# A change to a kernel

A Trainium2 kernel in Tile. Each change is traced through the code before it is run; then its result is given, and at the end why.

## The inputs

From the reference program:

~~~python
D_MODEL = 2048
BATCH = 1
SEQ = 256
DEPTH = 1
PLE_DIM = 256
EPS = 1e-6
SSM_HEAD_DIM = 64
SSM_INNER = D_MODEL
SSM_HEADS = SSM_INNER // SSM_HEAD_DIM
SSM_GROUPS = 4
SSM_STATE = 128
SSM_CONV = 4
SSM_CHUNK = 128
SSM_HPG = SSM_HEADS // SSM_GROUPS
SSM_CONV_CH = SSM_INNER + 2 * SSM_GROUPS * SSM_STATE
ATT_HEAD_DIM = 64
ATT_HEADS = D_MODEL // ATT_HEAD_DIM
ATT_KV_HEADS = ATT_HEADS // 4
ATT_REP = ATT_HEADS // ATT_KV_HEADS
ATT_INNER = ATT_HEADS * ATT_HEAD_DIM
ATT_KV_DIM = ATT_KV_HEADS * ATT_HEAD_DIM
WINDOW = 128
ROPE_THETA = 500000.0
ROPE_DIM = ATT_HEAD_DIM // 4
MIX_WIDTH = SSM_INNER + ATT_INNER
IN_WIDTH = SSM_INNER + SSM_CONV_CH + SSM_HEADS + ATT_INNER + 2 * ATT_KV_DIM
D_FF = 256 * ((8 * D_MODEL // 3 + 255) // 256)
FFN_CONV = 3
kernel_name = 'hymba_ssd_swa_convffn_ple'
~~~

The reference program's inputs, by name, type and shape:

~~~text
x: float32 [1, 256, 2048]
p: float32 [1, 1, 256, 256]
positions: int32 [1, 256]
attn_norm_g: float32 [1, 2048]
w_in: float32 [1, 2048, 8224]
conv_w: float32 [1, 4, 3072]
conv_b: float32 [1, 3072]
dt_bias: float32 [1, 32]
a_log: float32 [1, 32]
d_skip: float32 [1, 32]
ssm_norm_g: float32 [1, 2048]
q_norm_g: float32 [1, 64]
k_norm_g: float32 [1, 64]
sinks: float32 [1, 32]
w_out: float32 [1, 4096, 2048]
ffn_norm_g: float32 [1, 2048]
w_up: float32 [1, 2048, 11264]
ffn_conv_w: float32 [1, 3, 11264]
ffn_conv_b: float32 [1, 11264]
w_down: float32 [1, 5632, 2048]
ple_norm_g: float32 [1, 2048]
w_ple_gate: float32 [1, 2048, 2048]
w_ple_proj: float32 [1, 256, 2048]
ple_post_g: float32 [1, 2048]
~~~

## The kernel

This version passes the check below. Parts that the changes do not touch are left out, as marked.

~~~python
import math
from contextlib import ExitStack
from fractions import Fraction
import numpy as np
import concourse.bass as bass
import concourse.tile as tile
from concourse import mybir
from concourse._compat import with_exitstack
F32 = mybir.dt.float32
F32R = mybir.dt.float32r
I32 = mybir.dt.int32
U16 = mybir.dt.uint16
AF = mybir.ActivationFunctionType
ALU = mybir.AluOpType
AX = mybir.AxisListType
PSUM = bass.MemoryType.PSUM
P = 128
T = 256
NB = T // P
D = 2048
KT = D // P
EPS = 1e-6
NC = 512
KG = 4
KW = 2
WB = 4
WR = 7
LINE = 512
HD = 64
ROPE = 16
HALF = ROPE // 2
THETA = 500000.0
NEG = -3.0e38
DFF = 5632
NPAIR = DFF // NC
SEGS = [2, 2, 2, 2, 2, 1]
PI = Fraction("3.14159265358979323846264338327950288419716939937510582097494459230781640628620899")
ROUND = 12582912.0
def _parts(value, *bits):
    out = []
    for n in bits:
        head = Fraction(round(value * 2**n), 2**n)
        out.append(float(head))
        value -= head
    return out + [float(np.float32(float(value)))]
def _turns(value):
    t = value / (2 * PI)
    return _parts(t - round(t), 13, 26)
@with_exitstack
def hybrid_layer(
# ... lines 51 to 53 left out
    xT,
    pT,
    pos,
    gains,
    ssm_cw,
    ffn_cw,
    rows,
    ppg,
    w_in,
    w_dt,
    w_out,
    w_up,
    w_down,
    w_pg,
    w_pe,
    out,
):
    nc = tc.nc
    V, S, G, PE = nc.vector, nc.scalar, nc.gpsimd, nc.tensor
    lead = ctx.enter_context(tc.tile_pool(name="lead", bufs=1)).tile([P, 480], F32, tag="lead", name="lead")
    wp = ctx.enter_context(tc.tile_pool(name="wp", bufs=WB))
    act = ctx.enter_context(tc.tile_pool(name="act", bufs=1))
    const = ctx.enter_context(tc.tile_pool(name="const", bufs=1))
    small = ctx.enter_context(tc.tile_pool(name="small", bufs=2))
    ps_acc = ctx.enter_context(tc.tile_pool(name="ps_acc", bufs=2, space=PSUM))
    ps_tr = ctx.enter_context(tc.tile_pool(name="ps_tr", bufs=2, space=PSUM))
    ms_ = ExitStack()
    ps_ms = ms_.enter_context(tc.tile_pool(name="ps_ms", bufs=2, space=PSUM))
    uid = [0]
    def nm(s):
        uid[0] += 1
        return f"{s}_{uid[0]}"
    sizes = {}
    def sb(pool, shape, tag, dt=F32, bufs=None):
        kw = {} if bufs is None else {"bufs": bufs}
        size = math.prod(shape[1:]) * (2 if dt in (mybir.dt.bfloat16, U16) else 4)
        tags = sizes.setdefault(pool.id, {})
        tags[tag] = max(tags.get(tag, 0), -(-size // 32) * 32 * (bufs or pool.bufs))
        return pool.tile(shape, dt, tag=tag, name=nm(tag), **kw)
    def fill(pool):
        n = -sum(sizes[pool.id].values()) % LINE
        if n:
            G.memset(sb(pool, [P, n // 4], "fill", bufs=1), 0.0)
    def acc_pair():
        return [ps_acc.tile([P, NC], F32, tag=f"acc{b}", name=nm(f"acc{b}")) for b in range(NB)]
    def tr_tile():
        return ps_tr.tile([P, NC], F32, tag="tr", name=nm("tr"))
    def ms_tile():
        return ps_ms.tile([P, NC], F32, tag="ms", name=nm("ms"))
    hp = ctx.enter_context(tc.tile_pool(name="hp", bufs=1))
    hres = [sb(hp, [P, D], f"h{b}") for b in range(NB)]
    mix = ExitStack()
    yp_ = mix.enter_context(tc.tile_pool(name="yp", bufs=3))
    xin_ = ExitStack()
    xin = xin_.enter_context(tc.tile_pool(name="xin", bufs=1))
    gn = sb(const, [P, 4 * KT], "gains")
    nc.scalar.dma_start(gn, gains)
    def load_first(k, pieces=1):
        xt = sb(xin, [P, T], "xt", bufs=6)
        nc.sync.dma_start(xt, xT[:, k, :])
        w = sb(wp, [P, KW, NC], "w", bufs=WR)
        n = KW // pieces
        for c in range(0, KW, n):
            cs = slice(c, c + n)
            nc.sync.dma_start(w[:, cs, :], w_in[cs, k // KW, :, (k % KW) * NC : (k % KW + 1) * NC].rearrange("c p n -> p c n"))
        return w, xt
    first = [load_first(0, KW), load_first(1, KW)]
    ps = ms_tile()
    one = nc.const_aps.tensor(1.0, [P, NC], mybir.dt.bfloat16)
    for _ in range(13):
        PE.matmul(ps, lhsT=one[:, :P], rhs=one, start=True, stop=True)
    ident = sb(const, [P, P], "ident")
    V.memset(ident, 1.0)
    G.affine_select(out=ident, in_=ident, compare_op=ALU.is_equal, fill=0.0, base=0, pattern=[[-1, P]], channel_multiplier=1)
    triu = sb(const, [P, P], "triu")
    sel = sb(const, [64, 32], "sel")
    V.tensor_tensor(out=sel, in0=ident[:64, :32], in1=ident[:64, 32:64], op=ALU.add)
    V.memset(triu, 1.0)
    G.affine_select(out=triu, in_=triu, compare_op=ALU.is_ge, fill=0.0, base=0, pattern=[[1, P]], channel_multiplier=-1)
    band = sb(const, [P, 2 * P], "band")
    V.memset(band, 0.0)
    G.affine_select(out=band[:, :P], in_=band[:, :P], compare_op=ALU.is_gt, fill=NEG, base=0, pattern=[[1, P]], channel_multiplier=-1)
    G.affine_select(out=band[:, P:], in_=band[:, P:], compare_op=ALU.is_ge, fill=NEG, base=0, pattern=[[-1, P]], channel_multiplier=1)
    nhalf = sb(const, [P, 16], "nhalf")
    V.memset(nhalf, -0.5)
    G.memset(lead, 0.0)
    junk = sb(const, [P, 1], "junk")
    S.copy(junk, nhalf[:, :1])
    scw = sb(const, [P, 24 * 5], "scw")
    rw = sb(const, [P, 256], "rows")
    dtb, alog, dsk, sink = (rw[:, i * 32 : (i + 1) * 32] for i in range(4))
    qg, kg_ = rw[:, 128:192], rw[:, 192:256]
    g_attn, g_ffn, g_ple, g_ssm = (gn[:, i * KT : (i + 1) * KT] for i in range(4))
    posi = sb(const, [P, NB], "posi", I32)
    def rstd(ss, n, cols, tag):
        t = sb(small, [P, cols], "rs_t")
        V.tensor_scalar(t, ss, 1.0 / n, EPS, op0=ALU.mult, op1=ALU.add)
        r = sb(small, [P, cols], tag)
        G.tensor_tensor(out=r, in0=t, in1=nhalf[:, :cols], op=ALU.pow)
        return r
    def split(src, hi, lo, scale=None):
        if scale is None:
            S.copy(hi, src)
            V.tensor_tensor(out=lo, in0=src, in1=hi.bitcast(F32), op=ALU.subtract)
        else:
            S.activation(out=hi, in_=src, func=AF.Copy, scale=scale)
            V.scalar_tensor_tensor(out=lo, in0=src, scalar=scale, in1=hi.bitcast(F32), op0=ALU.mult, op1=ALU.subtract)
    def load_w(src, kt=KW, pieces=1):
        w = sb(wp, [P, KW, NC], "w", bufs=WR)
        wh = sb(wp, [P, KW, NC], "wh", F32R)
        wl = sb(wp, [P, KW, NC], "wl", F32R)
        n = kt * NC // pieces
        w2, wh2, wl2 = (t.rearrange("p a b -> p (a b)") for t in (w, wh, wl))
        for i in range(pieces):
            s = slice(i * n, (i + 1) * n)
            nc.sync.dma_start(w2[:, s], src[:, s])
            split(w2[:, s], wh2[:, s], wl2[:, s])
        return wh, wl
    def products(acc, lhs, w, k0, kt, total, apart=False, halves=False, whole=None):
        wh, wl = w
        order = [(i, b) for i in range(kt) for b in range(NB)]
        if apart:
            order.sort(key=lambda ib: ib[1])
        if halves:
            order = order[:kt]
        for i, b in order:
            k = k0 + i
            hi, lo = lhs(k, b)
            PE.matmul(acc[b], lhsT=hi, rhs=wh[:, i, :], start=(k == 0), stop=False)
            PE.matmul(acc[b], lhsT=hi, rhs=wl[:, i, :], start=False, stop=False)
            PE.matmul(acc[b], lhsT=lo, rhs=wh[:, i, :], start=False, stop=(k == total - 1 or (b == NB - 1 and k + 1 == whole)))
        if halves:
            b = NB - 1
            for c in range(0, NC, NC // 2):
                cs = slice(c, c + NC // 2)
                for i in range(kt):
                    hi, lo = lhs(k0 + i, b)
                    for left, right in ((hi, wh), (hi, wl), (lo, wh)):
                        PE.matmul(
                            acc[b][:, cs],
                            lhsT=left,
                            rhs=right[:, i, cs],
                            start=False,
                            stop=True,
                            skip_group_check=True,
                        )
    def gemm(acc, lhs, srcs, halves=False):
        for s, src in enumerate(srcs):
            last = s == len(srcs) - 1
            total = len(srcs) * KW
            products(acc, lhs, load_w(src), s * KW, KW, total, last, last and halves, total - KW if halves else None)
    class Lhs:
        def __init__(self, pool, kt, tag):
            self.t = [
                (sb(pool, [P, KG, T], f"{tag}h{g}", F32R), sb(pool, [P, KG, T], f"{tag}l{g}", F32R))
                for g in range((kt + KG - 1) // KG)
            ]
        def part(self, k):
            h, l = self.t[k // KG]
            return h[:, k % KG, :], l[:, k % KG, :]
        def __call__(self, k, b):
            h, l = self.part(k)
            return h[:, b * P : (b + 1) * P], l[:, b * P : (b + 1) * P]
    def transpose_split(src, lhs, k0, gain=None):
        for half in range(2):
            tr = tr_tile().rearrange("p (a t) -> p a t", a=2)
            for i in range(2):
                f = half * 2 + i
                for b in range(NB):
                    PE.transpose(tr[:, i, b * P : (b + 1) * P], src[b][:, f * P : (f + 1) * P], ident)
            k = k0 + half * 2
            if gain is None:
                h, l = lhs.t[k // KG]
                j = k % KG
                split(tr, h[:, j : j + 2, :], l[:, j : j + 2, :])
            else:
                for i in range(2):
                    h, l = lhs.part(k + i)
                    split(tr[:, i, :], h, l, gain[:, k + i : k + i + 1])
    def conv_tile(ps, dst, taps, bias):
        n = len(taps)
        S.activation(out=dst, in_=ps, func=AF.Identity, scale=taps[n - 1], bias=bias)
        for s in range(1, n):
            V.scalar_tensor_tensor(
                out=dst[:, s:], in0=ps[:, : T - s], scalar=taps[n - 1 - s], in1=dst[:, s:], op0=ALU.mult, op1=ALU.add
            )
    def conv_chunk(src, dst, cw, ntap, c0):
        for half in range(2):
            tr = tr_tile().rearrange("p (a t) -> p a t", a=2)
            for i in range(2):
                f = half * 2 + i
                for b in range(NB):
                    PE.transpose(tr[:, i, b * P : (b + 1) * P], src[b][:, f * P : (f + 1) * P], ident)
            for i in range(2):
                f = half * 2 + i
                w = cw[:, (c0 + f) * (ntap + 1) : (c0 + f + 1) * (ntap + 1)]
                conv_tile(tr[:, i, :], dst[:, f, :], [w[:, j : j + 1] for j in range(ntap)], w[:, ntap : ntap + 1])
    def bc(a, n):
        return a.unsqueeze(2).to_broadcast([P, a.shape[1], n])
    def v3(a, m):
        return a.rearrange("p (a b) -> p a b", a=m)
    aT = Lhs(act, KT, "a")
    ssx = sb(small, [P, NB], "ssx", bufs=1)
    rx = sb(const, [P, NB], "rx")
    dtT = sb(small, [64, T], "hsq")
    acc_b, acc_c = acc_pair(), acc_pair()
    with xin_:
# ... lines 261 to 263 left out
        def first_products(k, c):
            wh, wl = parts[k]
            acc = (acc_b, acc_c)[c]
            for part, wt in enumerate((wh, wh, wl)):
                for b in range(NB):
                    PE.matmul(acc[b], lhsT=aT(k, b)[part % 2], rhs=wt[:, c, :], start=(k == 0 and not part), stop=(k == KT - 1 and part == 2))
        dt_ps = ms_tile()
        def dt_products(k):
            hi, lo = aT.part(k)
            PE.matmul(dt_ps[:64, :T], lhsT=dhl[:, k, :], rhs=hi, start=(k == 0), stop=False, skip_group_check=True)
            PE.matmul(dt_ps[:32, :T], lhsT=dhl[:, k, :32], rhs=lo, start=False, stop=(k == KT - 1), skip_group_check=True)
        by_hand = ExitStack()
        by_hand.enter_context(tc.manual_schedule(engines={PE.engine}))
        for k in range(KT):
# ... lines 278 to 284 left out
            wh = sb(wp, [P, KW, NC], "wh", F32R)
            wl = sb(wp, [P, KW, NC], "wl", F32R)
# ... lines 287 to 304 left out
            if k in (11, 12, 13):
                for i in range(4 * k - 44, 4 * k - 40):
                    dt_products(i)
        for c in range(KW):
            for k in (KT - 2, KT - 1):
                first_products(k, c)
        for k in range(KT - 4, KT):
            dt_products(k)
        by_hand.close()
        rx_ = rstd(ssx, D, NB, "rx_")
        V.tensor_copy(rx, rx_)
    def in_chunk(c):
        acc = acc_pair()
        gemm(acc, aT, [w_in[c, g] for g in range(KT // KW)])
        return acc
    def evac_scaled(acc, pool, tag, bufs=None):
        res = []
        for b in range(NB):
            t = sb(pool, [P, NC], f"{tag}{b}", bufs=bufs)
            S.activation(out=t, in_=acc[b], func=AF.Copy, scale=rx[:, b : b + 1])
            res.append(t)
        return res
    def add_to_h(acc, n):
        for b in range(NB):
            hs = hres[b][:, n * NC : (n + 1) * NC]
            V.tensor_tensor(out=hs, in0=hs, in1=acc[b], op=ALU.add)
    def next_lhs(lhs, ss, n, gain):
        for b in range(NB):
            sq = sb(small, [P, NC], "hsq")
            S.activation(out=sq, in_=hres[b][:, n * NC : (n + 1) * NC], func=AF.Square, accum_out=ss[:, b, n : n + 1])
        transpose_split([hres[b][:, n * NC : (n + 1) * NC] for b in range(NB)], lhs, 4 * n, gain)
    def finish_rstd(ss, tag):
        s1 = sb(small, [P, NB], "s1")
        V.tensor_reduce(out=s1, in_=ss, axis=AX.X, op=ALU.add)
        return rstd(s1, D, NB, tag)
    def project(lhs, w, i0, ni, after=None):
        for n in range(4):
            acc = acc_pair()
            gemm(acc, lhs, [w[i, n] for i in range(i0 * KG // KW, (i0 + ni) * KG // KW)])
            add_to_h(acc, n)
            if after:
                after(n)
    held = {}
    with tc.tile_pool(name="ssd", bufs=1) as sp, tc.tile_pool(name="dram", bufs=1, space=bass.MemoryType.DRAM) as dp:
        BT = sb(sp, [P, 4, T], "BT")
        CT = sb(sp, [P, 4, T], "CT")
        for c, (acc, dst, tag) in enumerate(((acc_b, BT, "ct"), (acc_c, CT, "Xd"))):
            t = evac_scaled(acc, sp, tag, 1)
            if c == 0:
                S.copy(dtT, dt_ps[:64, :T])
            conv_chunk(t, dst, scw, 4, 16 + 4 * c)
            S.activation(out=dst, in_=dst, func=AF.Silu)
        tr = tr_tile()
        for b in range(NB):
            PE.matmul(tr[:, b * 32 : (b + 1) * 32], lhsT=dtT[:, b * P : (b + 1) * P], rhs=sel, start=True, stop=True)
        u = sb(sp, [P, 4, NB, 8], "dt_u")
        for b in range(NB):
# ... lines 362 to 369 left out
        V.scalar_tensor_tensor(out=e, in0=u, scalar=-1.0, in1=u, op0=ALU.mult, op1=ALU.min)
        S.activation(out=e, in_=e, func=AF.Exp)
        V.tensor_scalar_add(e1, e, 1.0)
        S.activation(out=l1, in_=e1, func=AF.Ln)
        V.scalar_tensor_tensor(out=e, in0=e1, scalar=-1.0, in1=e, op0=ALU.add, op1=ALU.subtract)
        V.reciprocal(e1, e1)
        V.tensor_tensor(out=e, in0=e, in1=e1, op=ALU.mult)
        V.scalar_tensor_tensor(out=dt, in0=u, scalar=0.0, in1=l1, op0=ALU.max, op1=ALU.add)
        V.tensor_tensor(out=dt, in0=dt, in1=e, op=ALU.subtract)
        dt4 = dt.rearrange("p (g c h) -> p g c h", g=4, c=NB)
        ea = sb(sp, [P, 32], "ea")
        S.activation(out=ea, in_=alog, func=AF.Exp)
# ... lines 382 to 395 left out
        scr = dp.tile([64, P], F32, tag="scr", name="scr")
        nc.sync.dma_start(scr, acsT)
        eacs = sb(sp, [P, 64], "eacs")
        S.activation(out=eacs, in_=acs, func=AF.Exp)
# ... lines 400 to 403 left out
                seg = sb(sp, [P, 8, P], "seg", bufs=3)
# ... lines 405 to 466 left out
        def ssd_gate(g):
            acc = in_chunk(3 + 2 * g)
            zs = []
            for b in range(NB):
                z = sb(sp, [P, NC], f"z{b}")
                S.activation(out=z, in_=acc[b], func=AF.Silu, scale=rx[:, b : b + 1])
                zs.append(z)
            return zs
# ... lines 475 to 487 left out
        with tc.tile_pool(name="rope", bufs=1) as rp:
# ... lines 489 to 494 left out
            n1, n2, kk, turn, mid, low = (sb(rp, [P, NB, HALF], t) for t in ("n1", "n2", "kk", "turn", "mid", "low"))
            def nearest(dst, src, scale):
                V.tensor_scalar(dst, src, scale, ROUND, op0=ALU.mult, op1=ALU.add)
                V.tensor_scalar_sub(dst, dst, ROUND)
            def add(dst, src, c):
                V.scalar_tensor_tensor(out=dst, in0=src, scalar=c, in1=dst, op0=ALU.mult, op1=ALU.add)
            per_turn = 1.0 / (2.0 * math.pi)
# ... lines 502 to 532 left out
            V.tensor_scalar(ang, ang, 3.1415925, -3.1415925, op0=ALU.min, op1=ALU.max)
            sin_t = sb(const, [P, NB, HALF], "sin")
            S.activation(out=sin_t, in_=ang, func=AF.Sin)
            V.scalar_tensor_tensor(out=kk, in0=ang, scalar=-1.0, in1=ang, op0=ALU.mult, op1=ALU.min)
            V.tensor_scalar_add(kk, kk, math.pi / 2)
            cos_t = sb(const, [P, NB, HALF], "cos")
            S.activation(out=cos_t, in_=kk, func=AF.Sin)
        fill(const)
        for g in range(4):
            held[g] = ssd_end(g, y, zs)
            if g < 3:
                y = ssd_x(g + 1)
                zs = ssd_gate(g + 1)
            if g < 1:
                project(*held.pop(g))
    ms_.close()
    hT = Lhs(act, KT, "a")
    ssh = sb(small, [P, NB, 4], "ssh", bufs=1)
    with tc.tile_pool(name="att_s", bufs=2) as as_, tc.tile_pool(name="att", bufs=2, reuse_waits="tile") as ap_, tc.tile_pool(name="ps_sc", bufs=1, space=PSUM) as ps_sc:
        qscaled = sb(as_, [P, HD], "qgs", bufs=1)
        V.tensor_scalar_mul(qscaled, qg, HD**-0.5)
        nsink = sb(as_, [P, 32], "nsink", bufs=1)
        V.tensor_scalar_mul(nsink, sink, -1.0)
        def tables(first, second, tag):
            own, other = (sb(as_, [P, NB, ROPE], f"{tag}{i}", bufs=1) for i in range(2))
            for hs, gain in ((slice(0, HALF), first), (slice(HALF, ROPE), second)):
                for t, table in ((own, cos_t), (other, sin_t)):
                    if gain is None:
                        V.tensor_copy(t[:, :, hs], table)
                    else:
                        V.tensor_tensor(out=t[:, :, hs], in0=table, in1=gain.unsqueeze(1).to_broadcast([P, NB, HALF]), op=ALU.mult)
            V.tensor_scalar_mul(other[:, :, HALF:], other[:, :, HALF:], -1.0)
            return own, other
        qrope = tables(qscaled[:, :HALF], qscaled[:, HALF:ROPE], "qr")
        krope = tables(None, None, "kr")
        kgain = sb(as_, [P, HD], "kgs", bufs=1)
        V.tensor_copy(kgain[:, :ROPE], kg_[:, :ROPE])
        V.tensor_tensor(out=kgain[:, ROPE:], in0=kg_[:, ROPE:], in1=qscaled[:, ROPE:], op=ALU.mult)
        def norm_rope(acc, b, rope, gain=None):
            r = sb(ap_, [P, NC], "qkr")
            S.activation(out=r, in_=acc[b], func=AF.Copy, scale=rx[:, b : b + 1])
            n = sb(small, [P, NC], "hsq")
            S.activation(out=n, in_=r, func=AF.Square)
            ss = sb(as_, [P, 8], "ss8")
# ... lines 577 to 588 left out
            return r
        def flipped(dst, n, put):
            half = sb(ap_, [P, 2, n], "half", U16)
            put(half)
            flip = sb(ap_, [P, 2 * n // P, P], "flip", U16)
            nc.sync.dma_start_transpose(flip, half.rearrange("p a n -> p (a n)"))
            G.tensor_copy(dst.bitcast(U16).rearrange("p c (t a) -> p c t a", a=2), flip.rearrange("p (a c) t -> p c t a", a=2))
        def halves(t):
            return t.bitcast(U16).rearrange("p (n a) -> p a n", a=2)
        qTs = {}
        def queries(j, acc):
            qTs[j] = []
            for b in range(NB):
                n = norm_rope(acc, b, qrope)
                qT = sb(ap_, [P, 4, P], f"qT{b}")
                flipped(qT, NC, lambda half: G.tensor_copy(half, halves(n)))
                qTs[j].append(qT)
        kT = sb(ap_, [P, 8, T], "kT", bufs=1)
        def keys(acc):
            for b in range(NB):
                n = norm_rope(acc, b, krope, kgain)
                def twice(half):
                    h5 = half.rearrange("p a (h e d) -> p a h e d", h=8, e=2)
                    for e in range(2):
                        G.tensor_copy(h5[:, :, :, e, :], halves(n).rearrange("p a (h d) -> p a h d", h=8))
                flipped(kT[:, :, b * P : (b + 1) * P], 2 * NC, twice)
        v = []
        def load_v(acc):
            for b in range(NB):
                t = sb(ap_, [P, NC], f"v{b}", bufs=1)
                S.activation(out=t, in_=acc[b], func=AF.Copy, scale=rx[:, b : b + 1])
                v.append(t)
        probs = {}
        def scores(j, b, kvs):
            W = (b + 1) * P
            m = 2 * len(kvs)
            qT = qTs[j][b]
            s = sb(ap_, [P, 2 * m, W], f"s{b}", bufs=2 + b)
            sc = ps_sc.tile([P, 2, 2 * NC // (2 * W), W], F32, tag="sc", name=nm("sc"))
            for kv in kvs:
                for i in range(2):
                    for e in range(2):
                        es = slice(e * HD, (e + 1) * HD)
                        PE.matmul(
                            sc[:, e, (kv - kvs[0]) * 2 + i, :], lhsT=qT[es, kv * 2 + i, :], rhs=kT[es, 2 * j + kv, :W], start=True, stop=True
                        )
            sc = sc.rearrange("p e m w -> p (e m) w")
            V.tensor_tensor(out=s, in0=sc, in1=band[:, 2 * P - W :].unsqueeze(1).to_broadcast([P, 2 * m, W]), op=ALU.add)
            h0 = j * 8 + kvs[0] * 4
            def pairs(a):
                return a[:, h0 : h0 + 2 * m].rearrange("p (m e) -> p e m", e=2)
            nm_ = sb(as_, [P, 2 * m], "nm")
            V.tensor_reduce(out=nm_, in_=s, axis=AX.X, op=ALU.max, negate=True)
            V.tensor_tensor(out=v3(nm_, 2), in0=v3(nm_, 2), in1=pairs(nsink), op=ALU.min)
            den = sb(as_, [P, 2 * m], "den")
            for h in range(2 * m):
                S.activation(out=s[:, h, :], in_=s[:, h, :], func=AF.Exp, bias=nm_[:, h : h + 1], accum_out=den[:, h : h + 1])
            es_ = sb(as_, [P, 2 * m], "es")
            V.tensor_tensor(out=v3(es_, 2), in0=v3(nm_, 2), in1=pairs(sink), op=ALU.add)
            S.activation(out=es_, in_=es_, func=AF.Exp)
            V.tensor_tensor(out=den, in0=den, in1=es_, op=ALU.add)
            V.reciprocal(den, den)
            if b:
                for h in range(2 * m):
                    S.activation(out=s[:, h, :], in_=s[:, h, :], func=AF.Copy, scale=den[:, h : h + 1])
            else:
                V.tensor_tensor(out=s, in0=s, in1=bc(den, W), op=ALU.mult)
            p = s.rearrange("p h w -> p (h w)")
            flipped(p.rearrange("p (c t) -> p c t", t=P), 2 * m * W, lambda half: S.copy(half, halves(p)))
            for kv in kvs:
                probs[j, b, kv] = [s[:, e * m + (kv - kvs[0]) * 2 :, :][:, :2].rearrange("p h (k t) -> p h k t", t=P) for e in range(2)]
        def values(j):
            yT = Lhs(yp_, KG, "y")
            for b in range(NB):
                o = tr_tile()
                for kv in range(2):
                    pT = probs.pop((j, b, kv))
                    vs = slice((2 * j + kv) * HD, (2 * j + kv + 1) * HD)
                    for kb in range(b + 1):
                        for e in range(2):
                            PE.matmul(
                                v3(o[e * HD : (e + 1) * HD, kv * 2 * P : (kv + 1) * 2 * P], 2),
                                lhsT=v[kb][:, vs],
                                rhs=pT[e][:, :, kb, :],
                                start=(kb == 0),
                                stop=(kb == b),
                                skip_group_check=True,
                            )
                hi, lo = (t[:, :, b * P : (b + 1) * P] for t in yT.t[0])
                split(v3(o, 4), hi, lo)
            held[4 + j] = (yT, w_out, 4 + j, 1)
        def chunk(c, then):
            acc = acc_pair()
            n = KT // KW
            for s in range(n):
                products(acc, aT, load_w(w_in[c, s]), s * KW, KW, KT, s == n - 1)
                if s == n - 1:
                    then(acc)
                yield
        def output(i):
            lhs, w, i0, ni = held.pop(i)
            for n in range(4):
                acc = acc_pair()
                for s in range(2):
                    products(acc, lhs, load_w(w[i0 * 2 + s, n]), s * KW, KW, KG, s == 1)
                    if s == 1:
                        add_to_h(acc, n)
                    yield
        at = {}
        for j, first, value in ((0, (28, 31, 34), 48), (1, (43, 46, 50), 64), (2, (58, 61, 65), 79), (3, (75, 77, 80), 93)):
            for n, (b, kvs) in zip(first, ((0, (0, 1)), (1, (0,)), (1, (1,)))):
                at[n] = lambda j=j, b=b, kvs=kvs: scores(j, b, kvs)
            at[value] = lambda j=j: values(j)
        for n in range(3):
            at[98 + 2 * n] = lambda n=n: next_lhs(hT, ssh, n, g_ffn)
        def q(j):
            return chunk(12 + j, lambda acc: queries(j, acc))
        slot = 0
        with tc.manual_schedule(engines={PE.engine}):
            for part in (
                lambda: chunk(10, keys),
                lambda: q(0),
                lambda: chunk(11, load_v),
                lambda: q(1),
                lambda: output(1),
                lambda: q(2),
                lambda: output(2),
                lambda: q(3),
                *(lambda i=i: output(i) for i in range(3, 8)),
            ):
                for _ in part():
                    if slot in at:
                        at[slot]()
                    slot += 1
        fill(as_)
        next_lhs(hT, ssh, 3, g_ffn)
    rh = finish_rstd(ssh, "rh")
    mix.close()
    pp = ctx.enter_context(tc.tile_pool(name="pe", bufs=1))
    pe = [sb(pp, [P, D], f"pe{b}") for b in range(NB)]
    fcw = sb(pp, [P, 88 * 4], "fcw")
    nc.scalar.dma_start(fcw, ffn_cw)
    fill(pp)
    ph = sb(pp, [P, 2, T], "ph", F32R)
    pl = sb(pp, [P, 2, T], "pl", F32R)
    ssp = sb(small, [P, NB, 4], "ssp", bufs=1)
    pt_ = v3(pe[0][:, : 2 * T], 2)
    nc.scalar.dma_start(pt_, pT)
    split(pt_, ph, pl)
    def embed():
        def plhs(k, b):
            return ph[:, k, b * P : (b + 1) * P], pl[:, k, b * P : (b + 1) * P]
        for n in range(4):
            acc = acc_pair()
            gemm(acc, plhs, [w_pe[n, g] for g in range(2 // KW)])
            for b in range(NB):
                pc = pe[b][:, n * NC : (n + 1) * NC]
                V.tensor_copy(pc, acc[b])
                sq = sb(small, [P, NC], "hsq")
                S.activation(out=sq, in_=pc, func=AF.Square, accum_out=ssp[:, b, n : n + 1])
    with tc.tile_pool(name="ffn", bufs=2) as fp:
        def up(c):
            acc = acc_pair()
            gemm(acc, hT, [w_up[c, g] for g in range(KT // KW)])
            uc = sb(fp, [P, 4, T], "uc", bufs=1)
            for b in range(NB):
                u_ = sb(fp, [P, NC], f"u{b}", bufs=1)
                S.activation(out=u_, in_=acc[b], func=AF.Copy, scale=rh[:, b : b + 1])
                half = sb(fp, [P, 2 * NC], f"half{b}", U16, 1)
                G.tensor_copy(half.rearrange("p (a n) -> p a n", a=2), u_.bitcast(U16).rearrange("p (n a) -> p a n", a=2))
                flip = sb(fp, [P, 8, P], f"flip{b}", U16, 1)
                nc.sync.dma_start_transpose(flip, half)
                G.tensor_copy(
                    uc[:, :, b * P : (b + 1) * P].bitcast(U16).rearrange("p f (t a) -> p f t a", a=2),
                    flip.rearrange("p (a f) t -> p f t a", a=2),
                )
            cv = sb(fp, [P, 4, T], f"cv{c // NPAIR}", bufs=2 - c // NPAIR)
            for f in range(4):
                w = fcw[:, (4 * c + f) * 4 : (4 * c + f + 1) * 4]
                conv_tile(uc[:, f, :], cv[:, f, :], [w[:, j : j + 1] for j in range(3)], w[:, 3:4])
            return cv
        pair = 0
        pending = []
        ssg = sb(small, [P, NB, 4], "ssg", bufs=1)
        for s, np_ in enumerate(SEGS):
            gT = Lhs(fp, KG * np_, "g")
            for i in range(np_):
                cg = up(pair + i)
                S.activation(out=cg, in_=cg, func=AF.Silu)
                cu = up(NPAIR + pair + i)
                G.tensor_tensor(out=cg, in0=cg, in1=cu, op=ALU.mult)
                split(cg, gT.t[i][0], gT.t[i][1])
            if pending:
                project(*pending.pop())
            pending.append((gT, w_down, pair, np_))
            pair += np_
        h2T = Lhs(act, KT, "a")
        project(*pending.pop(), lambda n: next_lhs(h2T, ssg, n, g_ple))
        embed()
    rg = finish_rstd(ssg, "rg")
    with tc.tile_pool(name="ple", bufs=2) as lp:
        pgt = sb(lp, [P, D], "ppg", bufs=1)
        nc.sync.dma_start(pgt, ppg.partition_broadcast(P))
        rp_ = finish_rstd(ssp, "rp")
        for b in range(NB):
            V.scalar_tensor_tensor(out=pe[b], in0=pe[b], scalar=rp_[:, b : b + 1], in1=pgt, op0=ALU.mult, op1=ALU.mult)
        for n in range(4):
            acc = acc_pair()
            gemm(acc, h2T, [w_pg[n, g] for g in range(KT // KW)], n == 3)
            step = NC if n < 3 else NC // 2
            for b in range(NB):
                for c in range(0, NC, step):
                    ns = slice(n * NC + c, n * NC + c + step)
                    sg = sb(lp, [P, step], f"sg{step}", bufs=4)
                    S.activation(out=sg, in_=acc[b][:, c : c + step], func=AF.Sigmoid, scale=rg[:, b : b + 1])
                    V.tensor_tensor(out=sg, in0=sg, in1=pe[b][:, ns], op=ALU.mult)
                    V.tensor_tensor(out=sg, in0=sg, in1=hres[b][:, ns], op=ALU.add)
                    nc.sync.dma_start(out[b][:, ns], sg)
    fill(small)
def _cols(w, c0, n=NC):
    k = w.shape[0]
    return w[:, c0 : c0 + n].reshape(k // (KW * P), KW, P, n).transpose(0, 2, 1, 3).reshape(k // (KW * P), P, KW * n)
def _layout(a):
    o = {}
    x = a["x"].reshape(T, D)
    o["x"] = x.reshape(NB, P, D)
    o["xT"] = x.T.reshape(KT, P, T).transpose(1, 0, 2)
    o["pT"] = a["p"].reshape(T, 256).T.reshape(2, P, T).transpose(1, 0, 2)
    o["pos"] = a["positions"].reshape(NB, P).T
    def feat(v):
        return v.reshape(-1, P).T
    o["gains"] = np.concatenate([feat(a[k].reshape(-1)) for k in ("attn_norm_g", "ffn_norm_g", "ple_norm_g", "ssm_norm_g")], axis=1)
    def taps(w, b):
        wb = np.concatenate([w[0], b], axis=0)
        return wb.T.reshape(-1, P, wb.shape[0]).transpose(1, 0, 2).reshape(P, -1)
    o["ssm_cw"] = taps(a["conv_w"], a["conv_b"])
    o["ffn_cw"] = taps(a["ffn_conv_w"], a["ffn_conv_b"])
    o["rows"] = np.concatenate([a[k].reshape(-1) for k in ("dt_bias", "a_log", "d_skip", "sinks", "q_norm_g", "k_norm_g")])
    o["ppg"] = a["ple_post_g"].reshape(-1)
    w = a["w_in"][0]
    z0, x0, b0, c0, d0, q0 = 0, 2048, 4096, 4608, 5120, 5152
    k0, v0 = q0 + 2048, q0 + 2560
    order = [b0, c0]
    for g in range(4):
        order += [x0 + g * NC, z0 + g * NC]
# ... lines 834 to 847 left out
def kernel(**inputs):
# ... lines 849 to 853 left out
    for name, a in laid.items():
        arrays[f"in_{name}_dram"] = a
        args[name] = nc.dram_tensor(f"in_{name}_dram", a.shape, mybir.dt.from_np(a.dtype), kind="ExternalInput").ap()
    args["out"] = nc.dram_tensor("out_0_dram", (NB, P, D), F32, kind="ExternalOutput").ap()
# ... lines 858 to 862 left out
~~~

## The check

Each version is built for the chip and then run in the instruction-level simulator with its race detector on. The run must end, and the outputs must be finite and agree with the reference within bounds. A version can fail by a data race, a semaphore race, a deadlock, NaN or inf, wrong values, a read of memory that it has not written, or a refusal by the build. The simulator fills memory that was never written with NaN and refuses most reads of bytes that still belong to an earlier tile. Tile gives a tile its slot at its first write; tiles of one tag take their slots in the order in which the code first writes them, while other ready work may be reordered; a deadlock over slots is found when the kernel is built.

## Change 1, to the kernel above

~~~diff
--- before.py
+++ after.py
@@ -75,8 +75,9 @@
     act = ctx.enter_context(tc.tile_pool(name="act", bufs=1))
     const = ctx.enter_context(tc.tile_pool(name="const", bufs=1))
     small = ctx.enter_context(tc.tile_pool(name="small", bufs=2))
-    ps_acc = ctx.enter_context(tc.tile_pool(name="ps_acc", bufs=2, space=PSUM))
-    ps_tr = ctx.enter_context(tc.tile_pool(name="ps_tr", bufs=2, space=PSUM))
+    mixer = ExitStack()
+    ps_acc = mixer.enter_context(tc.tile_pool(name="ps_acc", bufs=2, space=PSUM))
+    ps_tr = mixer.enter_context(tc.tile_pool(name="ps_tr", bufs=2, space=PSUM))
     ms_ = ExitStack()
     ps_ms = ms_.enter_context(tc.tile_pool(name="ps_ms", bufs=2, space=PSUM))
     uid = [0]
@@ -94,15 +95,23 @@
         n = -sum(sizes[pool.id].values()) % LINE
         if n:
             G.memset(sb(pool, [P, n // 4], "fill", bufs=1), 0.0)
+    banks = []
+    def bank():
+        return banks[0].tile([P, NC], F32, tag="b", name=nm("b"))
     def acc_pair():
+        if banks:
+            return [bank() for b in range(NB)]
         return [ps_acc.tile([P, NC], F32, tag=f"acc{b}", name=nm(f"acc{b}")) for b in range(NB)]
     def tr_tile():
+        if banks:
+            return bank()
         return ps_tr.tile([P, NC], F32, tag="tr", name=nm("tr"))
     def ms_tile():
         return ps_ms.tile([P, NC], F32, tag="ms", name=nm("ms"))
     hp = ctx.enter_context(tc.tile_pool(name="hp", bufs=1))
     hres = [sb(hp, [P, D], f"h{b}") for b in range(NB)]
     mix = ExitStack()
+    mc = mix.enter_context(tc.tile_pool(name="mc", bufs=1))
     yp_ = mix.enter_context(tc.tile_pool(name="yp", bufs=3))
     xin_ = ExitStack()
     xin = xin_.enter_context(tc.tile_pool(name="xin", bufs=1))
@@ -125,12 +134,12 @@
     ident = sb(const, [P, P], "ident")
     V.memset(ident, 1.0)
     G.affine_select(out=ident, in_=ident, compare_op=ALU.is_equal, fill=0.0, base=0, pattern=[[-1, P]], channel_multiplier=1)
-    triu = sb(const, [P, P], "triu")
-    sel = sb(const, [64, 32], "sel")
+    triu = sb(mc, [P, P], "triu")
+    sel = sb(mc, [64, 32], "sel")
     V.tensor_tensor(out=sel, in0=ident[:64, :32], in1=ident[:64, 32:64], op=ALU.add)
     V.memset(triu, 1.0)
     G.affine_select(out=triu, in_=triu, compare_op=ALU.is_ge, fill=0.0, base=0, pattern=[[1, P]], channel_multiplier=-1)
-    band = sb(const, [P, 2 * P], "band")
+    band = sb(mc, [P, 2 * P], "band")
     V.memset(band, 0.0)
     G.affine_select(out=band[:, :P], in_=band[:, :P], compare_op=ALU.is_gt, fill=NEG, base=0, pattern=[[1, P]], channel_multiplier=-1)
     G.affine_select(out=band[:, P:], in_=band[:, P:], compare_op=ALU.is_ge, fill=NEG, base=0, pattern=[[-1, P]], channel_multiplier=1)
@@ -139,12 +148,13 @@
     G.memset(lead, 0.0)
     junk = sb(const, [P, 1], "junk")
     S.copy(junk, nhalf[:, :1])
-    scw = sb(const, [P, 24 * 5], "scw")
-    rw = sb(const, [P, 256], "rows")
+    scw = sb(mc, [P, 24 * 5], "scw")
+    rw = sb(mc, [P, 256], "rows")
     dtb, alog, dsk, sink = (rw[:, i * 32 : (i + 1) * 32] for i in range(4))
     qg, kg_ = rw[:, 128:192], rw[:, 192:256]
     g_attn, g_ffn, g_ple, g_ssm = (gn[:, i * KT : (i + 1) * KT] for i in range(4))
     posi = sb(const, [P, NB], "posi", I32)
+    fill(mc)
     def rstd(ss, n, cols, tag):
         t = sb(small, [P, cols], "rs_t")
         V.tensor_scalar(t, ss, 1.0 / n, EPS, op0=ALU.mult, op1=ALU.add)
@@ -158,17 +168,17 @@
         else:
             S.activation(out=hi, in_=src, func=AF.Copy, scale=scale)
             V.scalar_tensor_tensor(out=lo, in0=src, scalar=scale, in1=hi.bitcast(F32), op0=ALU.mult, op1=ALU.subtract)
-    def load_w(src, kt=KW, pieces=1):
+    def load_raw(src):
         w = sb(wp, [P, KW, NC], "w", bufs=WR)
+        nc.sync.dma_start(w.rearrange("p a b -> p (a b)"), src)
+        return w
+    def split_w(w):
         wh = sb(wp, [P, KW, NC], "wh", F32R)
         wl = sb(wp, [P, KW, NC], "wl", F32R)
-        n = kt * NC // pieces
-        w2, wh2, wl2 = (t.rearrange("p a b -> p (a b)") for t in (w, wh, wl))
-        for i in range(pieces):
-            s = slice(i * n, (i + 1) * n)
-            nc.sync.dma_start(w2[:, s], src[:, s])
-            split(w2[:, s], wh2[:, s], wl2[:, s])
+        split(w, wh, wl)
         return wh, wl
+    def load_w(src):
+        return split_w(load_raw(src))
     def products(acc, lhs, w, k0, kt, total, apart=False, halves=False, whole=None):
         wh, wl = w
         order = [(i, b) for i in range(kt) for b in range(NB)]
@@ -197,8 +207,10 @@
                             stop=True,
                             skip_group_check=True,
                         )
-    def gemm(acc, lhs, srcs, halves=False):
+    def gemm(acc, lhs, srcs, halves=False, part=None):
         for s, src in enumerate(srcs):
+            if part is not None and s not in part:
+                continue
             last = s == len(srcs) - 1
             total = len(srcs) * KW
             products(acc, lhs, load_w(src), s * KW, KW, total, last, last and halves, total - KW if halves else None)
@@ -328,10 +340,11 @@
         for b in range(NB):
             hs = hres[b][:, n * NC : (n + 1) * NC]
             V.tensor_tensor(out=hs, in0=hs, in1=acc[b], op=ALU.add)
-    def next_lhs(lhs, ss, n, gain):
+    def squares(ss, n):
         for b in range(NB):
             sq = sb(small, [P, NC], "hsq")
             S.activation(out=sq, in_=hres[b][:, n * NC : (n + 1) * NC], func=AF.Square, accum_out=ss[:, b, n : n + 1])
+    def next_lhs(lhs, n, gain):
         transpose_split([hres[b][:, n * NC : (n + 1) * NC] for b in range(NB)], lhs, 4 * n, gain)
     def finish_rstd(ss, tag):
         s1 = sb(small, [P, NB], "s1")
@@ -546,7 +559,6 @@
             if g < 1:
                 project(*held.pop(g))
     ms_.close()
-    hT = Lhs(act, KT, "a")
     ssh = sb(small, [P, NB, 4], "ssh", bufs=1)
     with tc.tile_pool(name="att_s", bufs=2) as as_, tc.tile_pool(name="att", bufs=2, reuse_waits="tile") as ap_, tc.tile_pool(name="ps_sc", bufs=1, space=PSUM) as ps_sc:
         qscaled = sb(as_, [P, HD], "qgs", bufs=1)
@@ -700,7 +712,7 @@
                 at[n] = lambda j=j, b=b, kvs=kvs: scores(j, b, kvs)
             at[value] = lambda j=j: values(j)
         for n in range(3):
-            at[98 + 2 * n] = lambda n=n: next_lhs(hT, ssh, n, g_ffn)
+            at[98 + 2 * n] = lambda n=n: squares(ssh, n)
         def q(j):
             return chunk(12 + j, lambda acc: queries(j, acc))
         slot = 0
@@ -721,80 +733,207 @@
                         at[slot]()
                     slot += 1
         fill(as_)
-        next_lhs(hT, ssh, 3, g_ffn)
+        squares(ssh, 3)
     rh = finish_rstd(ssh, "rh")
     mix.close()
-    pp = ctx.enter_context(tc.tile_pool(name="pe", bufs=1))
-    pe = [sb(pp, [P, D], f"pe{b}") for b in range(NB)]
+    mixer.close()
+    banks.append(ctx.enter_context(tc.tile_pool(name="ps8", bufs=8, space=PSUM, reuse_waits="tile")))
+    pp = ctx.enter_context(tc.tile_pool(name="fcw", bufs=1))
     fcw = sb(pp, [P, 88 * 4], "fcw")
     nc.scalar.dma_start(fcw, ffn_cw)
     fill(pp)
-    ph = sb(pp, [P, 2, T], "ph", F32R)
-    pl = sb(pp, [P, 2, T], "pl", F32R)
-    ssp = sb(small, [P, NB, 4], "ssp", bufs=1)
-    pt_ = v3(pe[0][:, : 2 * T], 2)
-    nc.scalar.dma_start(pt_, pT)
-    split(pt_, ph, pl)
-    def embed():
-        def plhs(k, b):
-            return ph[:, k, b * P : (b + 1) * P], pl[:, k, b * P : (b + 1) * P]
-        for n in range(4):
+    scratch = ctx.enter_context(tc.tile_pool(name="pe_d", bufs=1, space=bass.MemoryType.DRAM))
+    pe_d = scratch.tile([NB, P, D], F32, tag="pe_d", name="pe_d")
+    by_hand = tc.manual_schedule(engines={PE.engine})
+    by_hand.__enter__()
+    with tc.tile_pool(name="ffn", bufs=2) as fp:
+        def staged(i):
+            return sb(fp, [P, NC], f"c{i}", bufs=1)
+        pt_ = sb(fp, [P, 4, T], "uc", bufs=1)[:, :2, :]
+        nc.scalar.dma_start(pt_, pT)
+        ph, pl = (sb(fp, [P, KG, T], f"g{e}0", F32R)[:, :2, :] for e in "hl")
+        split(pt_, ph, pl)
+        def embed(n):
             acc = acc_pair()
-            gemm(acc, plhs, [w_pe[n, g] for g in range(2 // KW)])
-            for b in range(NB):
-                pc = pe[b][:, n * NC : (n + 1) * NC]
-                V.tensor_copy(pc, acc[b])
-                sq = sb(small, [P, NC], "hsq")
-                S.activation(out=sq, in_=pc, func=AF.Square, accum_out=ssp[:, b, n : n + 1])
-    with tc.tile_pool(name="ffn", bufs=2) as fp:
-        def up(c):
-            acc = acc_pair()
-            gemm(acc, hT, [w_up[c, g] for g in range(KT // KW)])
+            gemm(acc, lambda k, b: (ph[:, k, b * P : (b + 1) * P], pl[:, k, b * P : (b + 1) * P]), [w_pe[n, 0]])
+            for b in range(NB):
+                t = staged(n % 2 * 2 + b)
+                V.tensor_copy(t, acc[b])
+                nc.scalar.dma_start(pe_d[b, :, n * NC : (n + 1) * NC], t)
+        normed = []
+        def norm(n):
+            t = sb(fp, [P, NB, NC], f"cv{n % 2}", bufs=1)
+            for b in range(NB):
+                hs = hres[b][:, n * NC : (n + 1) * NC]
+                if n:
+                    S.activation(out=t[:, b, :], in_=hs, func=AF.Copy, scale=rh[:, b : b + 1])
+                else:
+                    V.tensor_scalar_mul(t[:, b, :], hs, rh[:, b : b + 1])
+            normed.append(t)
+        mixed, plain = [], []
+        def left(n):
+            src = normed[n]
+            def flip(half):
+                tr = bank().rearrange("p (a t) -> p a t", a=2)
+                for i in range(2):
+                    f = half * 2 + i
+                    for b in range(NB):
+                        PE.transpose(tr[:, i, b * P : (b + 1) * P], src[:, b, f * P : (f + 1) * P], ident)
+                return tr
+            tr = flip(1)
+            h, l = (sb(fp, [P, 2, T], f"p{e}{n}", F32R, 1) for e in "hl")
+            for i in range(2):
+                k = 4 * n + 2 + i
+                split(tr[:, i, :], h[:, i, :], l[:, i, :], g_ffn[:, k : k + 1])
+            plain.append((h, l))
+            F = sb(fp, [P, 4, T], "uc", bufs=1).rearrange("p f (a t) -> p (f a) t", a=2)
+            tr = flip(0)
+            for i, dst in ((0, F[:, 0:8:7, :]), (1, F[:, 1:3, :])):
+                k = 4 * n + i
+                S.activation(out=dst, in_=v3(tr[:, i, :], 2), func=AF.Copy, scale=g_ffn[:, k : k + 1])
+            for o, x0, x1, op in ((3, 7, 2, ALU.add), (4, 3, 0, ALU.subtract), (5, 0, 7, ALU.subtract), (6, 1, 4, ALU.subtract)):
+                V.tensor_tensor(out=F[:, o, :], in0=F[:, x0, :], in1=F[:, x1, :], op=op)
+            hi, lo = (sb(act, [P, KG * T], f"a{e}{n}", F32R)[:, : 7 * P].rearrange("p (f t) -> p f t", f=7) for e in "hl")
+            split(F[:, :7, :], hi, lo)
+            mixed.append((hi, lo))
+        def run(acc, lhs, rhs, start, stop):
+            (hi, lo), (wh, wl) = lhs, rhs
+            PE.matmul(acc, lhsT=hi, rhs=wh, start=start, stop=False)
+            PE.matmul(acc, lhsT=hi, rhs=wl, start=False, stop=False)
+            PE.matmul(acc, lhsT=lo, rhs=wh, start=False, stop=stop)
+        P1, P6, P7, P5, Q2, Q4, Q3, Q22 = range(8)
+        A11, A12, A22, S1, S2, S3, S4 = range(7)
+        def cell_mixed(acc, q, c, first, last, fresh):
+            kp = 2 * q
+            wg, wu = (load_raw(w_up[n, kp]) for n in (c, NPAIR + c))
+            ta, tb = (sb(fp, [P, KW, NC], t, bufs=1) for t in ("ta", "tb"))
+            for o, x0, x1 in ((ta[:, 0], wu[:, 0], wg[:, 0]), (ta[:, 1], wu[:, 1], wu[:, 0]), (tb[:, 0], wu[:, 1], ta[:, 0]), (tb[:, 1], wg[:, 1], tb[:, 0])):
+                G.tensor_tensor(out=o, in0=x0, in1=x1, op=ALU.subtract)
+            g = split_w(wg)
+            v = [sb(fp, [P, NC], f"v{e}", F32R, 1) for e in "hl"]
+            split(wu[:, 1], *v)
+            a, b = split_w(ta), split_w(tb)
+            right = {P1: (g, 0), Q2: (g, 1), P5: (a, 0), P7: (a, 1), P6: (b, 0), Q4: (b, 1)}
+            hi, lo = mixed[q]
+            left_ = {P1: A11, Q2: A12, Q3: S4, P5: S1, P7: S3, P6: S2, Q4: A22}
+            order = (P1, P5, P7, P6, Q4, Q2, Q3) if first and fresh else (P1, Q2, Q3, P5, P7, P6, Q4)
+            for m in order:
+                f = left_[m]
+                if m == Q3:
+                    r = v
+                else:
+                    w, i = right[m]
+                    r = [t[:, i, :] for t in w]
+                run(acc[m], (hi[:, f, :], lo[:, f, :]), r, first and (fresh or m in (P1, P5, P6, P7)), last and (m in (P1, P5, P6, P7) or not fresh))
+        def cell_plain(acc, q, c, first, last, fresh):
+            kp = 2 * q + 1
+            h, l = plain[q]
+            for n, out_ in ((c, (Q2, Q4)), (NPAIR + c, (Q3, Q22))):
+                w = load_w(w_up[n, kp])
+                for b, m in enumerate(out_):
+                    for i in range(KW):
+                        bs = slice(b * P, (b + 1) * P)
+                        run(
+                            acc[m],
+                            (h[:, i, bs], l[:, i, bs]),
+                            [t[:, i, :] for t in w],
+                            first and (not fresh or m == Q22) and i == 0,
+                            last and (fresh or m == Q22) and i == KW - 1,
+                        )
+        def finish(c, us):
             uc = sb(fp, [P, 4, T], "uc", bufs=1)
             for b in range(NB):
-                u_ = sb(fp, [P, NC], f"u{b}", bufs=1)
-                S.activation(out=u_, in_=acc[b], func=AF.Copy, scale=rh[:, b : b + 1])
                 half = sb(fp, [P, 2 * NC], f"half{b}", U16, 1)
-                G.tensor_copy(half.rearrange("p (a n) -> p a n", a=2), u_.bitcast(U16).rearrange("p (n a) -> p a n", a=2))
+                G.tensor_copy(half.rearrange("p (a n) -> p a n", a=2), us[b].bitcast(U16).rearrange("p (n a) -> p a n", a=2))
                 flip = sb(fp, [P, 8, P], f"flip{b}", U16, 1)
                 nc.sync.dma_start_transpose(flip, half)
                 G.tensor_copy(
                     uc[:, :, b * P : (b + 1) * P].bitcast(U16).rearrange("p f (t a) -> p f t a", a=2),
                     flip.rearrange("p (a f) t -> p f t a", a=2),
                 )
-            cv = sb(fp, [P, 4, T], f"cv{c // NPAIR}", bufs=2 - c // NPAIR)
+            cv = sb(fp, [P, 4, T], f"cv{c // NPAIR}", bufs=1)
             for f in range(4):
                 w = fcw[:, (4 * c + f) * 4 : (4 * c + f + 1) * 4]
                 conv_tile(uc[:, f, :], cv[:, f, :], [w[:, j : j + 1] for j in range(3)], w[:, 3:4])
             return cv
+        def up(c, before=None):
+            acc = [bank() for _ in range(8)]
+            half = KT // KW // 2
+            cells = [(cell, q) for q in range(half) for cell in (cell_mixed, cell_plain)]
+            if before:
+                cells.sort(key=lambda cq: cq[0] is cell_mixed)
+            for cell, q in cells:
+                if before and cell is cell_plain:
+                    before(q)
+                cell(acc, q, c, q == 0, q == half - 1, not before)
+                if cell is cell_mixed and q == half - 1:
+                    c0, y, x, z = (staged(i) for i in range(4))
+                    S.copy(c0, acc[P1])
+                    V.tensor_tensor(out=x, in0=c0, in1=acc[P6], op=ALU.add)
+                    V.tensor_tensor(out=y, in0=x, in1=acc[P5], op=ALU.add)
+                    V.tensor_tensor(out=x, in0=x, in1=acc[P7], op=ALU.add)
+                    V.tensor_tensor(out=z, in0=x, in1=acc[P5], op=ALU.add)
+            for t, m in ((c0, Q2), (x, Q4), (y, Q3), (z, Q22)):
+                V.tensor_tensor(out=t, in0=t, in1=acc[m], op=ALU.add)
+            cg = finish(c, (c0, x))
+            S.activation(out=cg, in_=cg, func=AF.Silu)
+            cu = finish(NPAIR + c, (y, z))
+            G.tensor_tensor(out=cg, in0=cg, in1=cu, op=ALU.mult)
+            return cg
+        def boundary(q):
+            if q == 0:
+                for n in range(3):
+                    embed(n)
+                norm(0)
+                left(0)
+                norm(1)
+                embed(3)
+                left(1)
+            elif q < 3:
+                norm(q + 1)
+                left(q + 1)
+        def down(seg, ns, after=None):
+            lhs, i0, ni = seg
+            for n in ns:
+                acc = acc_pair()
+                gemm(acc, lhs, [w_down[i, n] for i in range(i0 * KG // KW, (i0 + ni) * KG // KW)])
+                add_to_h(acc, n)
+                if after:
+                    after(n)
         pair = 0
-        pending = []
+        pending = None
         ssg = sb(small, [P, NB, 4], "ssg", bufs=1)
-        for s, np_ in enumerate(SEGS):
+        for np_ in SEGS:
             gT = Lhs(fp, KG * np_, "g")
             for i in range(np_):
-                cg = up(pair + i)
-                S.activation(out=cg, in_=cg, func=AF.Silu)
-                cu = up(NPAIR + pair + i)
-                G.tensor_tensor(out=cg, in0=cg, in1=cu, op=ALU.mult)
+                cg = up(pair + i, None if pair + i else boundary)
                 split(cg, gT.t[i][0], gT.t[i][1])
-            if pending:
-                project(*pending.pop())
-            pending.append((gT, w_down, pair, np_))
+                if pending:
+                    down(pending, range(4)[i * 4 // np_ : (i + 1) * 4 // np_])
+            pending = (gT, pair, np_)
             pair += np_
         h2T = Lhs(act, KT, "a")
-        project(*pending.pop(), lambda n: next_lhs(h2T, ssg, n, g_ple))
-        embed()
+        def after(n):
+            squares(ssg, n)
+            if n:
+                next_lhs(h2T, n - 1, g_ple)
+        down(pending, range(4), after)
     rg = finish_rstd(ssg, "rg")
     with tc.tile_pool(name="ple", bufs=2) as lp:
         pgt = sb(lp, [P, D], "ppg", bufs=1)
-        nc.sync.dma_start(pgt, ppg.partition_broadcast(P))
-        rp_ = finish_rstd(ssp, "rp")
+        nc.scalar.dma_start(pgt, ppg.partition_broadcast(P))
+        pe = [sb(lp, [P, D], f"pe{b}", bufs=1) for b in range(NB)]
+        ssp = sb(lp, [P, NB], "ssp", bufs=1)
+        for b in range(NB):
+            nc.scalar.dma_start(pe[b], pe_d[b])
+            sq = sb(lp, [P, D], "sq", bufs=1)
+            S.activation(out=sq, in_=pe[b], func=AF.Square, accum_out=ssp[:, b : b + 1])
+        rp_ = rstd(ssp, D, NB, "rp")
         for b in range(NB):
             V.scalar_tensor_tensor(out=pe[b], in0=pe[b], scalar=rp_[:, b : b + 1], in1=pgt, op0=ALU.mult, op1=ALU.mult)
-        for n in range(4):
-            acc = acc_pair()
-            gemm(acc, h2T, [w_pg[n, g] for g in range(KT // KW)], n == 3)
+        def gate(n, acc, part=None):
+            gemm(acc, h2T, [w_pg[n, g] for g in range(KT // KW)], n == 3, part)
+        def end(n, acc):
             step = NC if n < 3 else NC // 2
             for b in range(NB):
                 for c in range(0, NC, step):
@@ -804,6 +943,18 @@
                     V.tensor_tensor(out=sg, in0=sg, in1=pe[b][:, ns], op=ALU.mult)
                     V.tensor_tensor(out=sg, in0=sg, in1=hres[b][:, ns], op=ALU.add)
                     nc.sync.dma_start(out[b][:, ns], sg)
+        accs = [acc_pair() for n in range(2)]
+        gate(0, accs[0], range(6))
+        next_lhs(h2T, 3, g_ple)
+        gate(1, accs[1], range(6))
+        for n in range(2):
+            gate(n, accs[n], range(6, 8))
+            end(n, accs[n])
+        for n in range(2, 4):
+            acc = acc_pair()
+            gate(n, acc)
+            end(n, acc)
+    by_hand.__exit__(None, None, None)
     fill(small)
 def _cols(w, c0, n=NC):
     k = w.shape[0]
~~~

### Trace

1. The hunks in order.
 - `ps_acc` and `ps_tr` move under `mixer`. `bank()` serves tag `b`.
 - `mc` takes `triu`, `sel`, `band`, `scw` and `rows`.
 - `load_w` becomes `load_raw` plus `split_w`. `gemm` gains `part`. `next_lhs` loses its squares.
 - `hT` goes. Slots 98, 100 and 102 only call `squares`.
 - After attention come pool `ps8` (8 banks), DRAM tile `pe_d` and a PE manual schedule up to the end.
 - `up` becomes a seven-product block scheme plus plain cells. `down` is spread between pairs.
 - The ending reloads `pe` and splits the gates for n = 0 and 1.

2. Pools. `acc0` and `acc1` with two buffers hold 4 banks, `tr` 2 and `ms` 2. `ms_.close()` frees `ms`, the attention `with` frees `ps_sc`, and `mixer.close()` frees the rest, so 8 banks are open to `ps8`. Is any `mc` tile read after `mix.close()`? `band`, `sink`, `qg` and `kg_` are read only inside attention; `scw`, `sel` and `triu` in the ssd part. Later code reads `ident`, `gn`, `nhalf`, `rh` and `fcw`, all outside `mc`. The writes of `scw` and `rows` lie in left-out lines.

3. SBUF during ffn, in bytes.
 - `fp`: c0..c3 8192, uc 4096, gh/gl 4 tags × 2 × 4096 = 32768, cv 8192, eight p tags 16384, ta/tb 8192, vh/vl 4096, half 4096, flip 4096. The sum is 90112.
 - Others: lead 1920, wp 28672 + 32768 = 61440, act 32768, hp 16384, const about 1536, small about 5120, fcw 1536. The sum is 120704.
 - The total is about 210816. The Trainium skill gives about 208 KiB usable, 212992, so roughly 2 KiB remain. Left-out lines could add small tags to `small` or `const`; on the printed lines it fits.

4. Left operands. `F` is [P, 8, 128]. For i = 0, `F[:, 0:8:7, :]` is planes 0 and 7: A11 and A21. For i = 1, planes 1 and 2 are A12 and A22. Then plane 3 = F7+F2 = A21+A22 = S1; plane 4 = S1−A11 = S2; plane 5 = A11−A21 = S3; plane 6 = A12−S2 = S4. All eight planes are written before `split(F[:, :7, :], ...)`. Each destination is 896 of the 1024 columns of tag `ah{n}`/`al{n}`, the size of the earlier `aT` tiles.

5. Token halves are mixed, so is the row scale applied first? `norm(n)` multiplies each token row by `rh` before the transpose, and the gain is per feature. The scale is no longer applied at evacuation, which is consistent.

6. Right operands. B11 = wg0, B21 = wg1, B12 = wu0, B22 = wu1. ta0 = B12−B11, ta1 = B22−B12, tb0 = B22−ta0, tb1 = B21−tb0. The maps give P1 = A11·B11, Q2 = A12·B21, Q3 = S4·B22, P5 = S1·ta0, P7 = S3·ta1, P6 = S2·tb0, Q4 = A22·tb1.
 With U = P1+P6: C11 = P1+Q2, C12 = U+P5+Q3, C21 = U+P7+Q4 (tb1 already carries the sign), C22 = U+P7+P5. The code forms c0 = P1, x = c0+P6, y = x+P5, x = x+P7, z = x+P5, then adds Q2, Q4, Q3 and Q22 to c0, x, y and z. These agree. The plain cell puts gate b0/b1 on Q2/Q4 and up b0/b1 on Q3/Q22. `finish(c, (c0, x))` and `finish(NPAIR + c, (y, z))` take matching halves.

7. Coverage of K. Mixed cell q reads `w_up[n, 2q]`, k = 4q and 4q+1, from `flip(0)`; plain reads 2q+1, k = 4q+2 and 4q+3, from `flip(1)`. For q = 0..3 all 16 k-tiles occur once.

8. Flags on a later pair (fresh True). Mixed q=0 starts all seven. Plain q=0 starts only Q22 at i=0. Mixed q=3 stops the four P banks, which staging reads next. Plain q=3 stops Q2, Q4, Q3 and Q22 at i=1; the final adds come after the loop. First pair (fresh False): the sort key puts plain cells first. Plain q=0 starts all four Q banks and plain q=3 stops Q22. Mixed q=0 starts only the P banks, and mixed q=3 stops the other seven. Every bank has one start and one stop before its reader.

9. Can PSUM slots close into a deadlock? In the first pair `boundary(0)` runs before any `acc` bank is written, so embed pairs and transposes rotate freely. Plain q=0 then holds 4 banks. `boundary(1)` and `boundary(2)` need two transpose banks each, out of the other 4. The mixed cells then take P1, P5, P7 and P6: eight in all. In a later pair the P banks start in slots freed by the earlier staging, the final adds or `add_to_h`. Q4, Q2 and Q3 wait at most on VectorE adds, which need no new bank. `down` takes pairs only after `up` has no more matmuls. At the end `accs` hold at most 4, and the two transposes of `next_lhs(h2T, 3)` take two of the others. No cycle appears.

10. SBUF slots. A mixed cell keeps g, a and b in `wh`, 3 of 4 slots. The next `load_w` takes the fourth, and the one after waits for P1 and Q2 (for P5 and P7 where q is 0), earlier in PE order. `v` waits for the previous Q3, also earlier. `norm(2)` reuses cv0 after `left(0)` has read it. `gh0` has two slots: ph, segment 0, then segment 1 after `embed(3)`. Segment 2 needs segment 0 released, and its `down` is `range(4)[0:2]` and `[2:4]` during segment 1. The last segment, np_ = 1, does all four columns of segment 4. `h2T` takes the `a` tags after the last mixed cell.

11. `boundary(0)` makes `plain[0]` and `plain[1]`, `boundary(1)` makes [2], `boundary(2)` makes [3]; `boundary(3)` does nothing. Each exists before its cell, and `mixed` is complete before the mixed cells begin.

12. `pe_d`. Eight [P, 512] stores cover both blocks; `pe[b]` loads [P, 2048] later on the same queue. The Trainium skill says two DMAs on one queue are not ordered and the completion semaphore is needed. The accesses go through a pool tile, `scratch.tile(...)`, so Tile tracks the write and read and adds that wait. `sq` with `accum_out` writes each column of `ssp` before `rstd`.

13. Operand legality. GpSimd reads only SBUF (wg, wu, ta, tb, us). Each VectorE add takes at most one PSUM input. Transposing DMAs stay on sync; the new scalar-queue DMAs are plain.

14. Ending. `range(6)` uses k 0..11, groups 0..2 of `h2T`, which `after(1..3)` wrote. Group 3 is written before steps 6 and 7. The start at k=0 and stop at k=15 survive `part`.

15. No fault is found on the printed lines. The riskiest access is the all-eight-bank accumulation under a fixed PE order; it is closed in the first pair by the sort key, which puts plain cells first, so that `boundary(1)` and `boundary(2)` find 4 banks free. What remains uncertain is the space margin of about 2 KiB. The version is expected to pass.

Verdict before the run: it passes the check (chance of passing: 82 in 100).

### Result

The version passed the check.

## Why change 1 passed

A near version deadlocked:

~~~text
DeadlockException: Deadlock detected!
Tile vh_1228_5824 (needed by I-5826, InstTensorCopy from kernel.py::166) is waiting for a slot of tag 'vh' of pool 'ffn' (bufs=1); all of that tag's slots are held by vh_1202_5711.
Tile b_1190_5671 (needed by I-5672, InstMatmult from kernel.py::781) is waiting for a slot of tag 'b' of pool 'ps8' (bufs=8); all of that tag's slots are held by b_1118_5412, b_1119_5413, b_1120_5414, b_1121_5415, b_1122_5416, b_1123_5417, b_1124_5418, b_1125_5419.
[cut]
~~~

From that version to this one (the hunks that bear on the fault; 2 others are left out):

~~~diff
--- before.py
+++ after.py
@@ -804,5 +804,5 @@
         P1, P6, P7, P5, Q2, Q4, Q3, Q22 = range(8)
         A11, A12, A22, S1, S2, S3, S4 = range(7)
-        def cell_mixed(acc, q, c, first, last):
+        def cell_mixed(acc, q, c, first, last, fresh):
             kp = 2 * q
             wg, wu = (load_raw(w_up[n, kp]) for n in (c, NPAIR + c))
@@ -817,5 +817,5 @@
             hi, lo = mixed[q]
             left_ = {P1: A11, Q2: A12, Q3: S4, P5: S1, P7: S3, P6: S2, Q4: A22}
-            order = (P1, P5, P7, P6, Q4, Q2, Q3) if first else (P1, Q2, Q3, P5, P7, P6, Q4)
+            order = (P1, P5, P7, P6, Q4, Q2, Q3) if first and fresh else (P1, Q2, Q3, P5, P7, P6, Q4)
             for m in order:
                 f = left_[m]
@@ -825,6 +825,6 @@
                     w, i = right[m]
                     r = [t[:, i, :] for t in w]
-                run(acc[m], (hi[:, f, :], lo[:, f, :]), r, first, last and m in (P1, P5, P6, P7))
-        def cell_plain(acc, q, c, first, last):
+                run(acc[m], (hi[:, f, :], lo[:, f, :]), r, first and (fresh or m in (P1, P5, P6, P7)), last and (m in (P1, P5, P6, P7) or not fresh))
+        def cell_plain(acc, q, c, first, last, fresh):
             kp = 2 * q + 1
             h, l = plain[q]
@@ -838,6 +838,6 @@
                             (h[:, i, bs], l[:, i, bs]),
                             [t[:, i, :] for t in w],
-                            first and m == Q22 and i == 0,
-                            last and i == KW - 1,
+                            first and (not fresh or m == Q22) and i == 0,
+                            last and (fresh or m == Q22) and i == KW - 1,
                         )
         def finish(c, us):
@@ -860,9 +860,12 @@
             acc = [bank() for _ in range(8)]
             half = KT // KW // 2
-            for q in range(half):
-                if before:
+            cells = [(cell, q) for q in range(half) for cell in (cell_mixed, cell_plain)]
+            if before:
+                cells.sort(key=lambda cq: cq[0] is cell_mixed)
+            for cell, q in cells:
+                if before and cell is cell_plain:
                     before(q)
-                cell_mixed(acc, q, c, q == 0, q == half - 1)
-                if q == half - 1:
+                cell(acc, q, c, q == 0, q == half - 1, not before)
+                if cell is cell_mixed and q == half - 1:
                     c0, y, x, z = (staged(i) for i in range(4))
                     S.copy(c0, acc[P1])
@@ -871,5 +874,4 @@
                     V.tensor_tensor(out=x, in0=x, in1=acc[P7], op=ALU.add)
                     V.tensor_tensor(out=z, in0=x, in1=acc[P5], op=ALU.add)
-                cell_plain(acc, q, c, q == 0, q == half - 1)
             for t, m in ((c0, Q2), (x, Q4), (y, Q3), (z, Q22)):
                 V.tensor_tensor(out=t, in0=t, in1=acc[m], op=ALU.add)
~~~

The eight banks of tag `b` in `ps8` were the place to break. `left(n)` takes two of them through `flip`, and PE order is fixed by `manual_schedule`.

In the near version the loop ran `before(q)` and then `cell_mixed` for each q. With `first` true, `cell_mixed` started seven banks at q = 0, and the plain cell started `Q22`. All eight were held when `before(1)` reached `left(2)`, whose transposes need new banks. No accumulator could be released before the later cells, and those stand behind the transposes on PE. The message fits: a matmul instruction waits for a slot of tag `b`, held by eight tiles numbered consecutively, `b_1118` to `b_1125`. Only `acc = [bank() for _ in range(8)]` takes eight banks in a row, so these are one `acc` list. The wait on `vh` likely follows, because the `v` of a next cell needs the blocked `Q3` matmul to finish.

Here `cells.sort(key=lambda cq: cq[0] is cell_mixed)` puts the four plain cells first. They start only Q2, Q4, Q3 and Q22, so four banks stay open while `boundary(1)` and `boundary(2)` run. The mixed cells start the P banks after the last `left`. The flags follow through `fresh`. The rule comes from the message and the code.

On a chip. No chip run of this version is shown, and a pass in the simulator leaves that open.

The trace in hindsight. The forecast was right. Step 9 decided it: four Q banks held, two more per `left`, the P banks last. Step 8 checked the start and stop flags that go with this order.

Step 10 counts the `wh` slots rightly; it leaves unsaid that in later cells the fourth slot must first be given up by an earlier tile. The conclusion that waits fall on earlier PE work holds.

Step 3 recounts: 90112 + 120704 = 210816, roughly 2,000 bytes below the limit of about 208 KiB. Its const and small shares rest partly on left-out lines; the pass settles that the space suffices in the build. Step 2 left the writes of `scw` and `rows` to left-out lines.

To carry over. When PE order is fixed by hand and accumulators take every bank of a shared PSUM tag, count the banks already started at each later transpose or helper matmul that needs a new one.
